# A change to a kernel

A Trainium2 kernel in raw Bass. Each change is traced through the code before it is run; then its result is given, and at the end why.

## The inputs

From the reference program:

~~~python
D_MODEL = 1024
BATCH = 1
SEQ = 512
DEPTH = 2
MEM_LEN = 256
D_FF = 2816
CONV_CH = 256
CONV_W = 31
SC_CH = 256
SC_W = 3
N_HEADS = 8
HEAD_DIM = 64
ATT_W = N_HEADS * HEAD_DIM
IDX_HEADS = 4
IDX_DIM = 64
TOPK_MAX = 256
Q_BLOCK = 128
ROPE_THETA = 10000.0
XA_HEADS = 4
XA_DIM = D_MODEL // XA_HEADS
MIX_W = CONV_CH + SC_CH + ATT_W
SPLIT_SIZES = (CONV_CH, CONV_CH,
               SC_CH, SC_CH, SC_CH,
               ATT_W, ATT_W, ATT_W,
               IDX_HEADS * IDX_DIM, IDX_DIM, IDX_HEADS)
N_IN = sum(SPLIT_SIZES)
SPLIT_POINTS = tuple(int(v) for v in np.cumsum(SPLIT_SIZES)[:-1])
IDX_SCALE = (IDX_HEADS ** -0.5) * (IDX_DIM ** -0.5)
RET_HEADS = 4
RET_QK_DIM = 64
RET_V_DIM = 128
RET_CHUNK = 128
DIFF_HEADS = 4
DIFF_HEAD_DIM = 64
DIFF_V_DIM = 2 * DIFF_HEAD_DIM
FFN_HIDDEN = ((int(math.ceil(8 * D_MODEL / 3)) + 255) // 256) * 256
NORM_EPS = 1e-6
RET_Q_W = RET_HEADS * RET_QK_DIM
RET_V_W = RET_HEADS * RET_V_DIM
DIFF_V_W = DIFF_HEADS * DIFF_V_DIM
def setup_inputs(seed=0):
    out = dict(first_inputs(seed))
    for name, value in second_inputs(seed + 1).items():
        if name != "x":
            out[name + "_2"] = value
    return out
def setup_inputs(seed=0):
    import zlib
    import numpy as np
    out = dict(_drawn_inputs(seed))
    spreads = {}
    factors = {'ffn1_norm': 3.291,
     'conf_ln_g': 4.903,
     'conf_ln_b': 4.841,
     'xa_norm': 8.0,
     'mem_norm': 8.0,
     'ffn2_norm': 5.337,
     'final_norm': 3.314,
     'ret_norm_2': 17.005,
     'diff_norm_2': 12.894,
     'ffn_norm_2': 2.979,
     'final_norm_2': 8.119}
    for name, (base, spread) in spreads.items():
        noise = np.random.default_rng([zlib.crc32(name.encode()), seed]).standard_normal(out[name].shape)
        drawn = base * np.exp(spread * noise) if base else spread * noise
        out[name] = __import__('jax').numpy.asarray(drawn.astype(out[name].dtype))
    for name, factor in factors.items():
        out[name] = (out[name] * factor).astype(out[name].dtype)
    return out
~~~

## The kernel

This version passes the check below. Parts that the changes do not touch are left out, as marked.

~~~python
import math
from contextlib import ExitStack, contextmanager
import numpy as np
import concourse.bass as bass
from concourse import mybir
F32 = mybir.dt.float32
F32R = mybir.dt.float32r
I32 = mybir.dt.int32
ACT = mybir.ActivationFunctionType
ALU = mybir.AluOpType
AX_X = mybir.AxisListType.X
P = 128
S = 512
D = 1024
F = 2816
KT = D // P
NQ = S // P
# ... lines 18 to 23 stand in the diff
LN_EPS = 1e-5
TAPS, SC_TAPS = 31, 3
# ... lines 26 to 36 left out
G_FFN1, G_FINAL, G_MIX, G_XA, G_MEM, G_FFN2, G_ATTN2, G_FINAL2, G_FFNN2 = 0, 16, 24, 40, 56, 72, 88, 104, 112
G_DW, G_DWB = 128, 252
G_JOINT = 280
# ... lines 40 to 52 left out
R_SLOTS = [12, 13, 14, 15, 18, 19, 20, 21]
R_HEADS = {16: (0, 1), 22: (2, 3)}
# ... lines 55 to 60 stand in the diff
O_WQ = O_OUT + 8
O_KV = O_WQ + 8
O_WO = O_KV + 16
O_FFN2 = O_WO + 8
N_L1 = O_FFN2 + N_FFN
O2_OUT = 24
O2_FFN = O2_OUT + 8
# ... lines 68 to 104 left out
class At:
    def __init__(self, base, i=0):
        self.base, self.i = base, i
        self.slot, self.no, self.turn = base % RING, base + 4 * i, base // RING + i
    def plus(self, c):
        return At(self.base + c, self.i)
def swapped(n, c):
    return c if (n - c % 2) % RING < 3 else c ^ 1
class Chain:
    def __init__(self, sem):
        self.sem, self.base, self.k = sem, 0, 0
    def done(self, eng, ins):
        ins.then_inc(self.sem, 1)
        self.k += 1
        eng.wait_ge(self.sem, self.base + self.k)
    @contextmanager
    def loop(self, eng, start, end, per):
        base, k = self.base, self.k
        with eng.Fori(start, end) as i:
            self.base = base + (i - start) * per
            yield i
            assert self.k == k + per, f"per should be {self.k - k}"
        self.base, self.k = base, k + per * (end - start)
def two_blocks(nc, A, out):
    ctx = ExitStack()
    with ctx:
        def sb(name, shape, dt=F32):
            return ctx.enter_context(nc.sbuf_tensor(name, shape, dt))
        def sem(name):
            return ctx.enter_context(nc.semaphore(name))
        x = sb("x", [P, KT * S])
        raw = sb("raw", [P, RING, CH])
        w_hi, w_lo = sb("w_hi", [P, RING, CH], F32R), sb("w_lo", [P, RING, CH], F32R)
        const = sb("const", [P, C_N])
        par = sb("par", [P, G_N])
# ... lines 140 to 146 stand in the diff
        spare = sb("spare", [P, 4 * KT * S])
        U_HI, U_LO, H_HI = 0, KT, 2 * KT
        bank = [ctx.enter_context(nc.psum_tensor(f"bank{i}", [P, S], F32)) for i in range(8)]
# ... lines 150 to 157 left out
        def view(at, n):
            return mem[:, at:at + n]
        def tile(t, k, n=1):
            if isinstance(k, int):
                return t[:, k * S:(k + n) * S]
            return t[:, bass.ds(k * S, n * S)]
        def col(k):
            return par[:, k:k + 1] if isinstance(k, int) else par[:, bass.ds(k, 1)]
        def f32(ap):
            return ap.bitcast(F32)
# ... lines 168 to 170 left out
        y_buf = [view(13572, S), view(14084, S)]
        square, diag = y_buf
        last_square = view(15108, S)
        rope_t = view(14596, S)
# ... lines 175 to 180 stand in the diff
        def pair_of(i):
            return early_s[i] if i < 3 else pair_s[i % 4]
        px = [tile(spare, U_HI + 4 + i)[:, 0:MEM] for i in range(4)]
        q_t, k_t, v_t = view(0, 2048), view(2048, 2048), view(4096, 2048)
        work = [view(6144 + WTILES[t], P * (t + 1)) for t in range(NQ)]
# ... lines 186 to 242 left out
        raw_in = [sem(f"raw_in{i}") for i in range(RING)]
# ... lines 244 to 247 left out
        rounded = sem("rounded")
        split = sem("split")
# ... lines 250 to 255 stand in the diff
        x_set, x_tr = sem("x_set"), sem("x_tr")
        par_tr, par_set, tab_set, pool_set = sem("par_tr"), sem("par_set"), sem("tab_set"), sem("pool_set")
        tab_sin, lam_exp = sem("tab_sin"), sem("lam_exp")
        f_tanh, f_prod, f_rounded, f_ready = sem("f_tanh"), sem("f_prod"), sem("f_rounded"), sem("f_ready")
# ... lines 260 to 288 left out
        block = ctx.enter_context(nc.Block())
        @block.sync
        def _(sp_e):
            def load(p, w, l, k0, kn, c, width=P):
                sp_e.wait_ge(split, p.no + 1)
# ... lines 294 to 307 stand in the diff
                with sp_e.Fori(0, chunks // 4) as i:
                    for j in range(4):
                        load(At(n + j, i), W[name], l, 0, KT, (i * 4 + (first + (swapped(n + j, j) if values else j))) * P)
            sp_e.dma_start(const[:, 0:2 * P], A["consts"][:, 0:2 * P]).then_inc(first_in, 16)
            sp_e.dma_start(par_in[0:2 * KT, 0:P], A["ffn1_norm"].rearrange("l (i c) -> (l i) c", c=P)).then_inc(first_in, 16)
            for t in range(NQ):
                sp_e.dma_start(x_in[:, t * D:(t + 1) * D], A["x"][0, t * P:(t + 1) * P, :]).then_inc(x_landed[t], 16)
# ... lines 315 to 318 left out
            sp_e.wait_ge(pool_set, 1)
# ... lines 320 to 323 left out
            for name, t, r in rows:
# ... lines 325 to 331 left out
                sp_e.dma_start(par_in[r:r + src.shape[0], t * P:(t + 1) * P], src).then_inc(par_in_set, 16)
            sp_e.dma_start(pos_i, A["positions"].to_broadcast([P, S])).then_inc(setup_in, 16)
            for i, name in enumerate(("lambda_q1_2", "lambda_k1_2", "lambda_q2_2", "lambda_k2_2")):
                sp_e.dma_start(lam_in[:, i * P:(i + 1) * P],
                               A[name].rearrange("(o l) d -> o (l d)", o=1).to_broadcast([P, P])).then_inc(setup_in, 16)
# ... lines 337 to 343 stand in the diff
                    if c == 9:
                        sp_e.wait_ge(roped, ROPES * l + 1)
                        sp_e.dma_start(k_idx[64:P, :], k_idx[0:64, :]).then_inc(k_low, 16)
                load_plain(n + O_OUT, l, "w_out", 8)
                sp_e.wait_ge(o_ready, PV1 * l + 4)
                sp_e.dma_start(mem_in.rearrange("p (t d) -> p t d", t=2),
                               A["mem"][0].rearrange("(t p) d -> p t d", p=P)).then_inc(mem_landed, 16)
                load_plain(n + O_WQ, l, "xa_wq", 8)
# ... lines 352 to 364 stand in the diff
            sp_e.wait_ge(stored, 16 * NQ)
        @block.tensor
        def _(pe):
            mm = nc.tensor.matmul
            def chunk(p, rhs_hi, rhs_lo, kn=KT, last=None, n=S, ks=None, order=None, to=None, after=None):
                order = order or range(kn)
                ks = ks or order
                if ks[0] == order[0]:
                    pe.wait_ge(split, p.no + RING + 1)
                    if after is None:
                        pe.wait_ge(taken, p.no + 1)
                    elif after is not FREE:
                        pe.wait_ge(taken, after + RING + 1)
# ... lines 378 to 387 left out
                if ks[-1] == order[-1]:
                    ins.then_inc(tiles, 1)
# ... lines 390 to 401 left out
            def spread(q):
                pe.wait_ge(stat_diag, q + 1)
                mm(bank[7][:, :], ones, diag, start=True, stop=True).then_inc(stat_bc, 1)
            def first_two(p, q, j, **kw):
# ... lines 406 to 408 left out
                chunk(p, u_hi, u_lo, last=last if j == 0 else None)
                if j == 0 and q and q != 8:
# ... lines 411 to 416 stand in the diff
                    pe.wait_ge(x_set, 16 + k - 1)
# ... lines 418 to 420 left out
            def ffn(n, q, f, end=False):
                for g, (f0, fn) in enumerate(F_GROUPS):
                    if g == 0:
                        if not q:
                            for k in range(KT):
                                pe.wait_ge(u_ready, k + 1)
                                chunk(At(n), u_hi, u_lo, ks=range(k, k + 1))
                        for j in range(0 if q else 1, 4):
                            if not q:
                                pe.wait_ge(x_set, j + 1)
                            first_two(At(n + j), q, j)
                            if not q and j == 1:
                                pe.wait_ge(x_set, KT)
                                pe.wait_ge(par_in_set, 16 * 15)
                                for t in range(3):
                                    ins = nc.tensor.transpose(bank[6][:, t * P:(t + 1) * P], par_in[:, t * P:(t + 1) * P], ident)
                                ins.then_inc(par_tr, 1)
# ... lines 438 to 445 stand in the diff
                        for k in range(KT):
                            chunk(At(n + k), h_hi, h_lo, kn=fn, last=(f_ready, F_TILES * f + (f0 + fn)) if k == 0 else None)
                            if k >= 2:
                                result_transpose(k - 2)
                        result_transpose(6)
                        stat(12)
                        result_transpose(7)
                        continue
                    with pe.Fori(0, 2) as i:
                        for j in range(4):
                            chunk(At(n + j, i), h_hi, h_lo, kn=fn,
                                  last=(f_ready, F_TILES * f + (f0 + fn)) if j == 0 else None)
                    n = n + 8
# ... lines 459 to 470 left out
            def values(p, hi, lo, blocks, outs, last, n=S, after=None):
                if blocks[0] == 0:
                    pe.wait_ge(split, p.no + RING + 2)
                    if after is None:
                        pe.wait_ge(taken, p.no + 2)
# ... lines 476 to 813 left out
        def _(act):
            a = nc.scalar.activation
            chain = Chain(chain_a)
            def round_weights(p, ahead=RING):
                act.wait_ge(raw_in[p.slot], (p.turn + (1 + ahead // 4)) * 16)
                if ahead:
                    act.wait_ge(tiles, p.no + 1)
                a(w_hi[:, p.slot, :], raw[:, p.slot, :], ACT.Copy).then_inc(rounded, 1)
            def finish(q, k, gain):
                a(tile(u_hi, k), tile(x, k), ACT.Copy, scale=col(gain)).then_inc(u_rounded, 1)
            def keep_rstd(q):
                act.wait_ge(stat_bc, q + 1)
                a(rstd[:, :], bank[7][:, :], ACT.Copy).then_inc(rstd_set, 1)
# ... lines 827 to 833 stand in the diff
                        act.wait_ge(taken, p.no + RING + 1)
                        a(tanh_t, gate_t, ACT.Tanh, scale=0.5).then_inc(f_tanh, 1)
# ... lines 836 to 844 stand in the diff
                        act.wait_ge(taken, n + RING + 1)
# ... lines 846 to 857 stand in the diff
                        step(p, more)
                        if end:
                            act.wait_ge(taken, p.no + RING + 1)
                            finish(q + 1, k, gain + k)
                        if end and joint:
                            a(tile(j_sq, k), tile(x, k), ACT.Square, scale=col(G_FINAL + k)).then_inc(j_squared, 1)
                    if end and not more:
                        for k in range(KT):
                            step(At(n + k), k < 4)
                            act.wait_ge(taken, n + k + RING + 1)
                            a(tile(z_in, k), tile(x, k), ACT.Copy, scale=col(gain + k)).then_inc(z_rounded, 1)
                        continue
                    with act.Fori(0, 2) as i:
                        for j in range(4):
                            down(At(n + j, i), i * 4 + j, True)
                    n = n + 8
            def plain_finish(n, q, gain):
                with act.Fori(0, 2) as i:
                    for j in range(4):
                        step(At(n + j, i))
                        act.wait_ge(taken, At(n + j, i).no + RING + 1)
                        finish(q, i * 4 + j, i * 4 + (gain + j))
            def values_stored(v0, n, c, dst, scales, to=None, more=True):
                p = At(n - c % 2)
                if c % 2:
                    act.wait_ge(tiles, p.no + 2)
                else:
                    act.wait_ge(v_mm, v0 + c // 2 + 1)
                for t in (2,) if c % 2 else (0, 1):
                    at = t * S + c // 2 * 2 * P
                    a(dst[:, at:at + 2 * P], block_at(p, t, to), ACT.Copy, scale=scales[:, t:t + 1]).then_inc(v_set, 1)
# ... lines 889 to 891 left out
            def keep_x(k):
                act.wait_ge(u_ready, k + 1)
                a(tile(x, k), bank[X_BANK[k]][:, :], ACT.Copy).then_inc(x_set, 1)
            round_weights(At(0), 0)
            act.wait_ge(par_set, 1)
            for k in range(KT):
                act.wait_ge(x_tr, k + 1)
                a(tile(u_hi, k), bank[X_BANK[k]][:, :], ACT.Copy, scale=col(G_FFN1 + k)).then_inc(u_rounded, 1)
# ... lines 900 to 911 left out
            act.wait_ge(par_set, 2)
# ... lines 913 to 917 left out
            a(sin_t[:, :], cos_t[:, :], ACT.Sin, scale=0.5)
            a(cos_half, cos_t[:, :], ACT.Sin, scale=0.5, bias=half_pi).then_inc(tab_sin, 1)
# ... lines 920 to 926 stand in the diff
                    a(work[t], work[t], ACT.Relu, scale=1e-8, bias=big).then_inc(masked, 1)
                for c in range(C_V2 + 1):
                    if c < C_V:
                        step(At(n0 + c))
# ... lines 931 to 945 left out
                    if C_Q <= p < C_V:
# ... lines 947 to 949 left out
                        if p >= C_Q + 2:
                            act.wait_ge(taken, n0 + p - 2 + RING + 1)
# ... lines 952 to 954 left out
                    if c in (C_AG, C_AG + 1):
                        act.wait_ge(taken, n0 + c + RING + 1)
                        a(y_buf[c % 2], y_buf[c % 2], ACT.Tanh, scale=0.5).then_inc(a_tanh, 1)
# ... lines 958 to 1047 left out
                for g in range(4):
                    p = At(L + O_KV + 8 + 2 * g)
                    act.wait_ge(tiles, p.no + 2)
                    a(vm[:, g * MEM:(g + 1) * MEM], bank[p.slot][:, 0:MEM], ACT.Copy).then_inc(v_set, 1)
# ... lines 1052 to 1055 left out
                for i in range(16 + LAG + 4):
                    n = i - LAG
                    if 0 <= n < 16:
# ... lines 1059 to 1062 left out
                        a(ptx[h % 2].rearrange("p (j n) -> p j n", j=2)[:, :, t * P:(t + 1) * P],
                          bank[T_BANK[n % 2]][:, 0:2 * P].rearrange("p (j n) -> p j n", n=P), ACT.Copy).then_inc(t_set, 1)
# ... lines 1065 to 1070 left out
                    if i in (8, 9):
                        step(p.plus(i - 8))
                    if n >= 4 and (n - 4) % 4 == 3:
                        h = (n - 4) // 4
                        act.wait_ge(pv_mm, PVMM1 * l + 4 + h + 1)
# ... lines 1076 to 1082 stand in the diff
                q, v0 = 8 + 2 * l, 4 + 4 * l
                s0, t0, pv0, o0 = 2 * SCORES1 + 16 * l, 2 * TRANS1 + 16 * l, 2 * PVMM1 + 16 * l, 2 * PV1 + 4 * l
                token_scale = inv if l else j_inv
                def decays(e):
                    if e:
                        act.wait_ge(r_dec, 8 * l + 4)
                    for x_ in range(2):
                        a(decay_t[x_], const[:, C_DEC:C_DEC + S], ACT.Exp, scale=LOG_GAMMA[2 * e + x_]).then_inc(dec_set, 1)
# ... lines 1091 to 1098 left out
                def d_copy(i):
# ... lines 1100 to 1102 left out
                    a(d_pt[i % 4], bank[6][:, 0:P * (i % 4 + 1)], ACT.Copy).then_inc(t_set, 1)
# ... lines 1104 to 1118 left out
                for c in range(24):
# ... lines 1120 to 1146 left out
                    if i >= 7 and i % 4 == 3:
                        h = (i - 7) // 4
                        act.wait_ge(d_tr, 4 * l + h + 1)
                        a(tile(h_hi, 4 + h), bank[6][:, :], ACT.Copy, scale=col(G_DIF + l)).then_inc(o_rounded, 1)
# ... lines 1151 to 1156 left out
                    if R_G <= c:
                        act.wait_ge(taken, L + c + RING + 1)
                        a(tanh_g[c % 2], gate_s[c - R_G], ACT.Tanh, scale=0.5).then_inc(g_tanh, 1)
# ... lines 1160 to 1165 left out
                    if c in VALUES2 and c % 2:
                        step(At(L + c - 1))
                        step(At(L + c))
                r_round(1)
                for h in (2, 3):
                    r_copy(h)
# ... lines 1172 to 1178 stand in the diff
                yt = y_out[:, t * D:(t + 1) * D]
                a(yt, yt, ACT.Copy, scale=inv[:, t:t + 1]).then_inc(y_scaled[t], 1)
        @block.vector
        def _(v):
            tt, ts, stt = nc.vector.tensor_tensor, nc.vector.tensor_scalar, nc.vector.scalar_tensor_tensor
            chain = Chain(chain_v)
            def rest_of_weights(p, ahead=RING):
                v.wait_ge(rounded, p.no + ahead + 1)
                tt(w_lo[:, p.slot, :], raw[:, p.slot, :], f32(w_hi[:, p.slot, :]), ALU.subtract).then_inc(split, 1)
            def rest(dst_hi, dst_lo, src, scale, e):
                stt(dst_lo, src, scale, f32(dst_hi), ALU.mult, ALU.subtract).then_inc(e, 1)
            def scaled(dst, p, factor=1.0, src=None):
                v.wait_ge(tiles, p.no + 1)
                stt(dst, (src or bank[p.slot])[:, :], factor, rstd[:, :], ALU.mult, ALU.mult).then_inc(taken, 1)
            def values_taken(v0, n, c, dst, scales, to=None, more=True):
                p, at = At(n - 1), 3 * S + c // 2 * 2 * P
                v.wait_ge(tiles, p.no + 2)
                v.wait_ge(v_set, v0 + c // 2 * 3 + 3)
                ts(dst[:, at:at + 2 * P], block_at(p, 3, to), scales[:, 3:4], None, ALU.mult).then_inc(taken, 2)
# ... lines 1198 to 1204 left out
            def norm_scale(q):
# ... lines 1206 to 1214 left out
                if q == 8:
                    chain.done(v, tt(j_inv, j_inv, inv, ALU.mult))
                make_diag(j_inv if q == 8 else inv, diag, stat_diag)
                if q == 8:
                    make_diag(inv, j_diag, j_diag_set)
# ... lines 1220 to 1225 stand in the diff
            def result(k):
                v.wait_ge(x_tr, 8 + k + 1)
                nc.vector.tensor_copy(y_out.rearrange("p (t d) -> p t d", t=NQ)[:, :, k * P:(k + 1) * P],
                                      bank[4 + k % 2][:, :].rearrange("p (t n) -> p t n", n=P)).then_inc(x_set, 1)
            def ffn(n, q, f, gain, factor, more=True):
                for g, (f0, fn) in enumerate(F_GROUPS):
                    def gate(p, f_at):
                        if f_at is not None:
                            v.wait_ge(f_ready, F_TILES * f + (f_at - 1) + 1)
                        v.wait_ge(tiles, p.no + 1)
                        tt(gate_t, bank[p.slot][:, :], rstd[:, :], ALU.mult).then_inc(taken, 1)
                    def up(p, f_at, h_at):
                        v.wait_ge(tiles, p.no + 1)
                        tt(up_t, bank[p.slot][:, :], rstd[:, :], ALU.mult).then_inc(taken, 1)
                        v.wait_ge(f_tanh, F_TILES * f + f_at + 1)
                        chain.done(v, stt(gate_t, tanh_t, 1.0, gate_t, ALU.add, ALU.mult))
                        tt(gate_t, gate_t, up_t, ALU.mult).then_inc(f_prod, 1)
# ... lines 1243 to 1248 stand in the diff
                            norm_scale(q)
                        v.wait_ge(rstd_set, q + 1)
                        gate(At(n), None)
                        up(At(n + 1), 0, 0)
                        rest_of_weights(At(n + 2))
# ... lines 1254 to 1265 stand in the diff
                        for k in range(KT):
                            residual(At(n + k), k, factor)
                            if k < 4:
                                rest_of_weights(At(n + k))
                            if k == KT - 1:
                                v.wait_ge(taken, n + k + RING + 1)
                                tt(last_square, tile(x, k), tile(x, k), ALU.mult).then_inc(last_squared, 1)
# ... lines 1273 to 1284 left out
            def plain_finish(n, q, gain):
                with v.Fori(0, 2) as i:
                    for j in range(4):
                        residual(At(n + j, i), i * 4 + j, 1.0)
                        rest_of_weights(At(n + j, i))
                        finish(q, i * 4 + j, i * 4 + (gain + j))
            def normalise(i, p, s_at):
                v.wait_ge(p_exp, s_at + 1)
                chain.done(v, nc.vector.reciprocal(row_inv[i % 4], row_sum[i % 4]))
# ... lines 1294 to 1299 stand in the diff
            rest_of_weights(At(0), 0)
            for k in range(KT):
                v.wait_ge(u_rounded, k + 1)
                rest(tile(u_hi, k), tile(u_lo, k), bank[X_BANK[k]][:, :], col(G_FFN1 + k), u_ready)
# ... lines 1304 to 1306 left out
            ts(var, var, 1.0 / D, EPS, ALU.mult, ALU.add).then_inc(stat_var, 1)
# ... lines 1308 to 1317 left out
            ins.then_inc(par_set, 1)
# ... lines 1319 to 1324 left out
            stt(cos_t[:, :], turns, -TWO_PI[2], ang, ALU.mult, ALU.add).then_inc(tab_set, 1)
# ... lines 1326 to 1582 left out
            for l in range(2):
# ... lines 1584 to 1614 left out
                def d_normalise(i):
                    b = i % 4
                    p0, p1 = d_s[b]
# ... lines 1618 to 1635 left out
                def gate(h):
                    v.wait_ge(g_tanh, 4 * l + h + 1)
                    chain.done(v, stt(gate_s[h], tanh_g[h % 2], 1.0, gate_s[h], ALU.add, ALU.mult))
# ... lines 1639 to 1710 left out
        def _(pool):
            tt, ts = nc.gpsimd.tensor_tensor, nc.gpsimd.tensor_scalar
            chain = Chain(chain_p)
            def add_square(k):
                chain.done(pool, tt(square, tile(x, k), tile(x, k), ALU.mult))
                tt(sumsq, sumsq, square, ALU.add).then_inc(sq_sum, 1)
            def clear_sum():
                chain.done(pool, nc.gpsimd.memset(sumsq, 0.0))
            def squares(n, q):
                pool.wait_ge(taken, n + RING + 1)
# ... lines 1721 to 1723 left out
                with chain.loop(pool, 0, 2, 8 if q == 8 else 4) as i:
                    for j in range(4):
# ... lines 1726 to 1728 left out
                        pool.wait_ge(taken, At(n + j, i).no + RING + 1)
# ... lines 1730 to 1733 left out
            def norm_inv(q):
                pool.wait_ge(stat_var, q + 1)
# ... lines 1736 to 1741 stand in the diff
            nc.gpsimd.memset(big, BIG).then_inc(pool_set, 1)
            pool.wait_ge(pool_set, 3)
            norm_inv(0)
# ... lines 1745 to 1750 stand in the diff
                for i in range(2):
                    ins = nc.gpsimd.memset(a_pad[i][:, 0:PAD], 0.0)
                ins.then_inc(pads, 1)
                for c in range(4, N_IN1):
                    for n in taps_at(c):
# ... lines 1756 to 1760 left out
                        tt(conv[n % 2], conv[n % 2], tap_t[n % 4], ALU.add).then_inc(tap_added, 1)
                pool.wait_ge(taken, n0 + C_Q + RING)
                pool.wait_ge(tap_added, ADDED * (l + 1))
                for c in range(2):
# ... lines 1765 to 1769 left out
                    tt(yb_t[c], yb_t[c], b_gate[c], ALU.mult).then_inc(y_made, 1)
                    pool.wait_ge(y_made, 2 * l + c + 1)
                for c in range(2):
                    pool.wait_ge(ln_cent, 2 * l + c + 1)
                    tt(y_buf[c], conv[c], conv[c], ALU.mult).then_inc(ln_sq, 1)
                pool.wait_ge(ln_v, l + 1)
                tt(ln_inv, ln_var, minus_half[:, 0:NQ], ALU.pow).then_inc(ln_i, 1)
                squares(L + O_OUT, 4 * l + 2)
                norm_inv(4 * l + 2)
                pool.wait_ge(mem_sq, 2 * l + 2)
                chain.done(pool, ts(mem_var, mem_var, 1.0 / D, EPS, ALU.mult, ALU.add))
# ... lines 1781 to 1786 stand in the diff
                L = L2_AT[l]
                turned = from_slot(L + O2_OUT)
                if l:
                    norm_inv(8 + 2 * l)
                def power(var_, c, ready, count, e):
                    pool.wait_ge(ready, count)
                    tt(var_[:, c], var_[:, c], minus_half[:, c], ALU.pow).then_inc(e, 1)
# ... lines 1794 to 1797 left out
                    power(d_var, slice(4 * h, 4 * h + 4), d_var_set, 4 * l + h + 1, d_inv_set)
# ... lines 1799 to 1804 stand in the diff
                    clear_sum()
                    for k in range(KT - 1):
                        pool.wait_ge(taken, n + k + RING + 1)
# ... lines 1808 to 1813 left out
INPUTS = [
    "x", "mem", "positions", "ffn1_norm", "ffn1_w_gate", "ffn1_w_up", "ffn1_w_down", "mix_norm", "w_in", "conf_dw",
    "conf_dw_b", "conf_ln_g", "conf_ln_b", "sc_dw", "w_out", "xa_norm", "mem_norm", "xa_wq", "xa_wkv", "xa_wo",
    "ffn2_norm", "ffn2_w_gate", "ffn2_w_up", "ffn2_w_down", "final_norm", "attn_norm_2", "w_in_2", "ret_norm_2",
    "lambda_q1_2", "lambda_k1_2", "lambda_q2_2", "lambda_k2_2", "diff_norm_2", "w_out_2", "ffn_norm_2",
    "w_gate_2", "w_up_2", "w_down_2", "final_norm_2",
]
# ... lines 1821 to 1827 stand in the diff
           for name, a in arrays.items()}
# ... lines 1829 to 1832 left out
~~~

## The check

Each version is built for the chip and then run in the instruction-level simulator with its race detector on. The run must end, and the outputs must be finite and agree with the reference within bounds. A version can fail by a data race, a semaphore race, a deadlock, NaN or inf, wrong values, a read of memory that it has not written, or a refusal by the build. The simulator fills memory that was never written with NaN and refuses most reads of bytes that still belong to an earlier tile.

## Change 1, to the kernel above

~~~diff
--- before.py
+++ after.py
@@ -18,6 +18,8 @@
 MEM = 256
 RING = 4
 CH = KT * P
+HC = CH // 2
+HS = S // 2
 BIG = 1e30
 TAKEN = -3e38
 EPS = 1e-6
@@ -55,6 +57,11 @@
 R_BACK = {20: (0, 1)}
 F_GROUPS = [(0, 8), (8, 8), (16, 6)]
 F_TILES = F // P
+FAST = {3: 0, 4: 1, 7: 2, 9: 3, 11: 4}
+FAST_PAIRS = 10
+FAST_AT = [-1, 3, 7, 10]
+S1, S3, S2, S4 = range(4)
+T1, T3, T2, T4 = range(4)
 N_FFN = 2 * F_TILES + KT * len(F_GROUPS)
 O_MIX = N_FFN
 O_OUT = O_MIX + len(IN1)
@@ -140,7 +147,13 @@
         cos_t, sin_t = sb("cos_t", [P, S]), sb("sin_t", [P, S])
         rstd = sb("rstd", [P, S])
         small = sb("small", [P, 128])
+        with ExitStack() as operands:
+            before_t = operands.enter_context(nc.sbuf_tensor("before_t", [P, 5 * S], F32))
+            t_hi, t_lo = (operands.enter_context(nc.sbuf_tensor(n, [P, 4, KT // 2, HS], F32R)) for n in ("t_hi", "t_lo"))
         mem = sb("mem", [P, 16140])
+        with ExitStack() as operands:
+            sum_hi, sum_lo = (operands.enter_context(nc.sbuf_tensor(n, [P, 4 * HC], F32R)) for n in ("sum_hi", "sum_lo"))
+        sums = sb("sums", [P, 8 * HC])
         with ExitStack() as operands:
             u_hi, u_lo, h_hi, h_lo = (
                 operands.enter_context(nc.sbuf_tensor(n, [P, KT * S], F32R)) for n in ("u_hi", "u_lo", "h_hi", "h_lo"))
@@ -175,6 +188,11 @@
         sumsq = rope_t
         conv = [view(15108, S), view(15620, S)]
         gate_t, tanh_t, up_t = view(0, S), view(S, S), view(2 * S, S)
+        kept, part_2, part_3 = view(3 * S, S), view(4 * S, HS), view(4 * S + HS, HS)
+        w_sum = view(10752, 4 * HC)
+        u_half = sums.rearrange("p (k s n) -> p k s n", s=2, n=HS)
+        t_sum = [u_half[:, 0:4, 0, :], u_half[:, 0:4, 1, :], u_half[:, 4:8, 1, :], u_half[:, 4:8, 0, :]]
+        t_sign = [1.0, 1.0, -1.0, 1.0]
         pair_s = [[tile(spare, U_HI + 2 * b + i) for i in range(2)] for b in range(4)]
         early_s = [[spare[:, S * k + at:S * k + at + P * (i + 1)] for k, at in to]
                    for i, to in enumerate((((H_HI, 0), (H_HI, P)), ((H_HI + 1, 0), (H_HI + 1, 2 * P)), ((3 * KT, 0), (3 * KT + 1, 0))))]
@@ -250,6 +268,9 @@
         tiles = sem("tiles")
         taken = sem("taken")
         u_rounded, u_ready = sem("u_rounded"), sem("u_ready")
+        t_src, t_made, t_rounded, t_split = sem("t_src"), sem("t_made"), sem("t_rounded"), sem("t_split")
+        s_made, s_rounded, s_split = sem("s_made"), sem("s_rounded"), sem("s_split")
+        w_mm, w_kept = sem("w_mm"), sem("w_kept")
         sq_sum, last_squared = sem("sq_sum"), sem("last_squared")
         stat_mm, stat_var, stat_inv, stat_diag, stat_bc, rstd_set = (
             sem(n) for n in ("stat_mm", "stat_var", "stat_inv", "stat_diag", "stat_bc", "rstd_set"))
@@ -294,14 +315,18 @@
                 dst = raw[:, p.slot, 0:kn * P].rearrange("p (k n) -> p k n", n=P)[:, :, 0:width]
                 cols = slice(c, c + width) if isinstance(c, int) else bass.ds(c, width)
                 sp_e.dma_start(dst, w[l, :, k0:k0 + kn, cols]).then_inc(raw_in[p.slot], 16)
-            def load_ffn(n, l, gate, up, down, ahead=0):
-                for f0, fn in F_GROUPS:
-                    with sp_e.Fori(0 if f0 else ahead, fn // 2) as i:
+            def load_ffn(n, l, gate, up, down, ahead=0, fast=None):
+                for g, (f0, fn) in enumerate(F_GROUPS):
+                    for i in range(0 if f0 else ahead, fn // 2):
                         for j in range(4):
+                            if j == 2 and fast is not None:
+                                sp_e.wait_ge(s_made, i + 2 + FAST_PAIRS * fast + FAST_AT[g])
                             load(At(n + j, i), W[up if j % 2 else gate], l, 0, KT, (i * 2 + (f0 + j // 2)) * P)
                     n = n + 2 * fn
                     with sp_e.Fori(0, 2) as i:
                         for j in range(4):
+                            if j == 2 and fast is not None:
+                                sp_e.wait_ge(s_made, 2 + FAST_PAIRS * fast + FAST_AT[g + 1])
                             load(At(n + j, i), W[down], l, f0, fn, (i * 4 + j) * P)
                     n = n + 8
             def load_plain(n, l, name, chunks, first=0, values=False):
@@ -337,7 +362,7 @@
             sp_e.dma_start(const[:, 2 * P:C_N], A["consts"][:, 2 * P:C_N]).then_inc(setup_in, 16)
             for l in range(2):
                 n = L1_AT[l]
-                load_ffn(n, l, "ffn1_w_gate", "ffn1_w_up", "ffn1_w_down", ahead=1 - l)
+                load_ffn(n, l, "ffn1_w_gate", "ffn1_w_up", "ffn1_w_down", ahead=1 - l, fast=FAST.get(4 * l))
                 for c in range(N_IN1):
                     first, width = IN1[c if c < C_V else C_V + swapped(n + O_MIX + c, c - C_V)]
                     load(At(n + O_MIX + c), W["w_in"], l, 0, KT, first, width)
@@ -352,13 +377,13 @@
                 load_plain(n + O_KV, l, "xa_wkv", 8)
                 load_plain(n + O_KV + 8, l, "xa_wkv", 8, first=8, values=True)
                 load_plain(n + O_WO, l, "xa_wo", 8)
-                load_ffn(n + O_FFN2, l, "ffn2_w_gate", "ffn2_w_up", "ffn2_w_down")
+                load_ffn(n + O_FFN2, l, "ffn2_w_gate", "ffn2_w_up", "ffn2_w_down", fast=FAST[4 * l + 3])
             for l in range(2):
                 n = L2_AT[l]
                 for c in range(24):
                     load(At(n + c), W["w_in_2"], l, 0, KT, IN2[c] * P)
                 load_plain(n + O2_OUT, l, "w_out_2", 8)
-                load_ffn(n + O2_FFN, l, "w_gate_2", "w_up_2", "w_down_2")
+                load_ffn(n + O2_FFN, l, "w_gate_2", "w_up_2", "w_down_2", fast=FAST[9 + 2 * l])
             for t in (0, 2, 1, 3):
                 sp_e.wait_ge(y_scaled[t], 1)
                 sp_e.dma_start(out[0, t * P:(t + 1) * P, :], y_out[:, t * D:(t + 1) * D]).then_inc(stored, 16)
@@ -411,6 +436,40 @@
                     stat(q)
                 if j == 1 and q and q != 8:
                     spread(q)
+            def product(o, w, rhs):
+                for k in range(KT // 2):
+                    (wh, wl), (rh, rl) = w(k), rhs(k)
+                    mm(o, wh, rh, start=k == 0, stop=False)
+                    mm(o, wh, rl, start=False, stop=False)
+                    ins = mm(o, wl, rh, start=False, stop=k == KT // 2 - 1)
+                return ins
+            def fast_pair(p, m, fast):
+                p1 = p.plus(1)
+                m1, m5 = bank[p.slot][:, 0:HS], bank[p.slot][:, HS:S]
+                m2, m3 = bank[p1.slot][:, 0:HS], bank[p1.slot][:, HS:S]
+                m6, m7 = bank[RING][:, 0:HS], bank[RING][:, HS:S]
+                m4 = bank[RING + 1][:, 0:HS]
+                def plain_w(slot, half):
+                    return lambda k: tuple(w[:, slot, half * HC + k * P:half * HC + (k + 1) * P] for w in (w_hi, w_lo))
+                def summed_w(j):
+                    return lambda k: tuple(w[:, j * HC + k * P:j * HC + (k + 1) * P] for w in (sum_hi, sum_lo))
+                def plain_u(half, tokens):
+                    return lambda k: tuple(u[:, (4 * half + k) * S + tokens * HS:(4 * half + k) * S + (tokens + 1) * HS]
+                                           for u in (u_hi, u_lo))
+                def summed_u(j):
+                    return lambda k: (t_hi[:, j, k, :], t_lo[:, j, k, :])
+                pe.wait_ge(split, p.no + RING + 1)
+                pe.wait_ge(taken, p1.no + 1)
+                product(m1, plain_w(p.slot, 0), plain_u(0, 0))
+                product(m2, plain_w(p.slot, 1), plain_u(1, 0)).then_inc(tiles, 1)
+                pe.wait_ge(t_split, 4 * (fast + 1))
+                pe.wait_ge(s_split, m + 2)
+                product(m5, summed_w(S1), summed_u(T1)).then_inc(w_mm, 1)
+                product(m6, summed_w(S2), summed_u(T2)).then_inc(w_mm, 1)
+                product(m3, summed_w(S4), plain_u(1, 1)).then_inc(w_mm, 1)
+                product(m7, summed_w(S3), summed_u(T3)).then_inc(w_mm, 1)
+                pe.wait_ge(split, p1.no + RING + 1)
+                product(m4, plain_w(p1.slot, 1), summed_u(T4)).then_inc(tiles, 1)
             def result_transpose(k):
                 pe.wait_ge(z_rounded, k + 1)
                 if k >= 2:
@@ -438,8 +497,10 @@
                             if not q and j == 2:
                                 spread(0)
                     with pe.Fori(1 if g == 0 else 0, fn // 2) as i:
-                        for j in range(4):
+                        for j in range(2 if q in FAST else 4):
                             chunk(At(n + j, i), u_hi, u_lo)
+                        if q in FAST:
+                            fast_pair(At(n + 2, i), i + (FAST_PAIRS * FAST[q] + FAST_AT[g]), FAST[q])
                     n = n + 2 * fn
                     pe.wait_ge(f_ready, F_TILES * f + f0 + fn - 2)
                     if end and g == len(F_GROUPS) - 1:
@@ -827,7 +888,15 @@
             def step(p, more=True):
                 if more:
                     round_weights(p)
-            def ffn(n, q, f, gain, more=True, joint=False):
+            def plain_sources(q, gain):
+                for k in range(KT):
+                    ins = a(tile(sums, k), tile(x, k), ACT.Copy, scale=col(gain + k))
+                ins.then_inc(t_src, 1)
+            def round_summed(q, j):
+                act.wait_ge(t_made, 4 * FAST[q] + j + 1)
+                a(t_hi[:, j], t_sum[j], ACT.Copy, scale=t_sign[j]).then_inc(t_rounded, 1)
+            def ffn(n, q, f, gain, more=True, joint=False, own=None):
+                fast = FAST.get(q)
                 for g, (f0, fn) in enumerate(F_GROUPS):
                     def pair(p, f_at, h_at):
                         step(p)
@@ -836,9 +905,31 @@
                         step(p.plus(1))
                         act.wait_ge(f_prod, F_TILES * f + f_at + 1)
                         a(tile(h_hi, h_at), gate_t, ACT.Copy).then_inc(f_rounded, 1)
+                    def fast_pairs(p, m, f_at, h_at):
+                        q2, q3 = p.plus(2), p.plus(3)
+                        act.wait_ge(t_split, 4 * (fast + 1))
+                        act.wait_ge(s_made, m + 3)
+                        act.wait_ge(w_mm, m * 4 + 4)
+                        a(sum_hi[:, :], w_sum, ACT.Copy).then_inc(s_rounded, 1)
+                        step(p)
+                        act.wait_ge(taken, p.no + RING + 1)
+                        a(tanh_t, gate_t, ACT.Tanh, scale=0.5).then_inc(f_tanh, 1)
+                        step(p.plus(1))
+                        act.wait_ge(f_prod, F_TILES * f + f_at + 1)
+                        a(tile(h_hi, h_at), gate_t, ACT.Copy).then_inc(f_rounded, 1)
+                        step(q2)
+                        act.wait_ge(w_mm, m * 4 + 5)
+                        a(kept, bank[q2.slot][:, :], ACT.Copy).then_inc(w_kept, 1)
+                        act.wait_ge(taken, q2.no + RING + 1)
+                        a(tanh_t, gate_t, ACT.Tanh, scale=0.5).then_inc(f_tanh, 1)
+                        step(q3)
+                        act.wait_ge(f_prod, F_TILES * f + f_at + 2)
+                        a(tile(h_hi, h_at + 1), gate_t, ACT.Copy).then_inc(f_rounded, 1)
                     if g == 0:
                         if q:
                             step(At(n))
+                        if fast is not None:
+                            plain_sources(q, own)
                         step(At(n + 1))
                         if q:
                             keep_rstd(q)
@@ -846,12 +937,26 @@
                         a(tanh_t, gate_t, ACT.Tanh, scale=0.5).then_inc(f_tanh, 1)
                         act.wait_ge(f_prod, F_TILES * f + 1)
                         a(tile(h_hi, 0), gate_t, ACT.Copy).then_inc(f_rounded, 1)
-                        pair(At(n + 2), 1, 1)
-                        if not q:
-                            act.wait_ge(par_set, 3)
+                        if fast is None:
+                            pair(At(n + 2), 1, 1)
+                            if not q:
+                                act.wait_ge(par_set, 3)
+                        else:
+                            step(At(n + 2))
+                            act.wait_ge(taken, n + 2 + RING + 1)
+                            a(tanh_t, gate_t, ACT.Tanh, scale=0.5).then_inc(f_tanh, 1)
+                            for j in (T1, T3, T2):
+                                round_summed(q, j)
+                            step(At(n + 3))
+                            act.wait_ge(f_prod, F_TILES * f + 2)
+                            a(tile(h_hi, 1), gate_t, ACT.Copy).then_inc(f_rounded, 1)
+                            round_summed(q, T4)
                     with act.Fori(1 if g == 0 else 0, fn // 2) as i:
-                        for jj in range(2):
-                            pair(At(n + 2 * jj, i), i * 2 + (f0 + jj), i * 2 + jj)
+                        if fast is None:
+                            for jj in range(2):
+                                pair(At(n + 2 * jj, i), i * 2 + (f0 + jj), i * 2 + jj)
+                        else:
+                            fast_pairs(At(n, i), i + (FAST_PAIRS * fast + FAST_AT[g]), i * 2 + f0, i * 2)
                     n = n + 2 * fn
                     end = g == len(F_GROUPS) - 1
                     def down(p, k, more):
@@ -920,7 +1025,7 @@
             for l in range(2):
                 L = L1_AT[l]
                 turned = from_slot(L + O_OUT)
-                ffn(L, 4 * l, 2 * l, G_MIX + 8 * l)
+                ffn(L, 4 * l, 2 * l, G_MIX + 8 * l, own=G_FFN1 + 8 * l)
                 n0, q, r0 = L + O_MIX, 4 * l + 1, ROPES * l
                 def mask_of(t):
                     act.wait_ge(topped, 3 * l + t)
@@ -1076,7 +1181,7 @@
                         for d in range(2):
                             a(tile(h_hi, 2 * h + d), turned[(2 * h + d + 1) % 3][:, :], ACT.Copy).then_inc(o_rounded, 1)
                 plain_finish(L + O_WO, 4 * l + 3, G_FFN2 + 8 * l)
-                ffn(L + O_FFN2, 4 * l + 3, 2 * l + 1, G_JOINT if l else G_FFN1 + 8, joint=l == 1)
+                ffn(L + O_FFN2, 4 * l + 3, 2 * l + 1, G_JOINT if l else G_FFN1 + 8, joint=l == 1, own=G_FFN2 + 8 * l)
             for l in range(2):
                 L = L2_AT[l]
                 turned = from_slot(L + O2_OUT)
@@ -1172,7 +1277,7 @@
                 for h in (2, 3):
                     r_round(h)
                 plain_finish(L + O2_OUT, 9 + 2 * l, G_FFNN2 + 8 * l)
-                ffn(L + O2_FFN, 9 + 2 * l, 4 + l, G_ATTN2 + 8 * (l + 1), more=l == 0)
+                ffn(L + O2_FFN, 9 + 2 * l, 4 + l, G_ATTN2 + 8 * (l + 1), more=l == 0, own=G_FFNN2 + 8 * l)
             act.wait_ge(stat_inv, 13)
             act.wait_ge(x_set, 24)
             for t in range(2):
@@ -1220,6 +1325,12 @@
             def finish(q, k, gain):
                 v.wait_ge(u_rounded, k + 8 * q + 1)
                 rest(tile(u_hi, k), tile(u_lo, k), tile(x, k), col(gain), u_ready)
+            def rest_of_sums(m):
+                v.wait_ge(s_rounded, m + 1)
+                tt(sum_lo[:, :], w_sum, f32(sum_hi[:, :]), ALU.subtract).then_inc(s_split, 1)
+            def rest_of_summed(q, j):
+                v.wait_ge(t_rounded, 4 * FAST[q] + j + 1)
+                stt(t_lo[:, j], t_sum[j], t_sign[j], f32(t_hi[:, j]), ALU.mult, ALU.subtract).then_inc(t_split, 1)
             def residual(p, k, factor):
                 v.wait_ge(tiles, p.no + 1)
                 stt(tile(x, k), bank[p.slot][:, :], factor, tile(x, k), ALU.mult, ALU.add).then_inc(taken, 1)
@@ -1243,6 +1354,29 @@
                         rest_of_weights(p)
                         v.wait_ge(f_rounded, F_TILES * f + f_at + 1)
                         rest(tile(h_hi, h_at), tile(h_lo, h_at), gate_t, 1.0, f_ready)
+                    def fast_gate(p, m, f_at):
+                        v.wait_ge(w_kept, m + 1)
+                        v.wait_ge(w_mm, m * 4 + 6)
+                        tt(part_2, bank[RING][:, 0:HS], kept[:, 0:HS], ALU.add)
+                        v.wait_ge(f_ready, F_TILES * f + f_at)
+                        v.wait_ge(w_mm, m * 4 + 7)
+                        chain.done(v, tt(gate_t, bank[p.plus(1).slot][:, :], kept, ALU.add))
+                        chain.done(v, tt(gate_t[:, HS:S], gate_t[:, HS:S], part_2, ALU.add))
+                        tt(gate_t, gate_t, rstd[:, :], ALU.mult).then_inc(taken, 1)
+                    def fast_up(p, m, f_at, h_at):
+                        v.wait_ge(w_mm, m * 4 + 8)
+                        chain.done(v, tt(part_3, bank[RING][:, HS:S], part_2, ALU.add))
+                        stt(up_t[:, HS:S], part_3, -1.0, kept[:, HS:S], ALU.mult, ALU.subtract)
+                        v.wait_ge(tiles, p.no + 1)
+                        chain.done(v, stt(up_t[:, 0:HS], part_3, -1.0, bank[RING + 1][:, 0:HS], ALU.mult, ALU.subtract))
+                        tt(up_t, up_t, rstd[:, :], ALU.mult).then_inc(taken, 1)
+                        v.wait_ge(f_tanh, F_TILES * f + f_at + 1)
+                        chain.done(v, stt(gate_t, tanh_t, 1.0, gate_t, ALU.add, ALU.mult))
+                        tt(gate_t, gate_t, up_t, ALU.mult).then_inc(f_prod, 1)
+                        rest_of_weights(p)
+                        v.wait_ge(f_rounded, F_TILES * f + f_at + 1)
+                        rest(tile(h_hi, h_at), tile(h_lo, h_at), gate_t, 1.0, f_ready)
+                    fast = FAST.get(q)
                     if g == 0:
                         rest_of_weights(At(n))
                         if q:
@@ -1254,12 +1388,27 @@
                         gate(At(n + 2), 1)
                         if not q:
                             tables()
+                        if fast is not None:
+                            for j in (T1, T3, T2):
+                                rest_of_summed(q, j)
                         up(At(n + 3), 1, 1)
-                    with chain.loop(v, 1 if g == 0 else 0, fn // 2, 2) as i:
-                        for jj in range(2):
-                            rest_of_weights(At(n + 2 * jj, i))
-                            gate(At(n + 2 * jj, i), i * 2 + (f0 + jj))
-                            up(At(n + 2 * jj + 1, i), i * 2 + (f0 + jj), i * 2 + jj)
+                        if fast is not None:
+                            rest_of_summed(q, T4)
+                    with chain.loop(v, 1 if g == 0 else 0, fn // 2, 2 if fast is None else 6) as i:
+                        if fast is None:
+                            for jj in range(2):
+                                rest_of_weights(At(n + 2 * jj, i))
+                                gate(At(n + 2 * jj, i), i * 2 + (f0 + jj))
+                                up(At(n + 2 * jj + 1, i), i * 2 + (f0 + jj), i * 2 + jj)
+                        else:
+                            m = i + (FAST_PAIRS * fast + FAST_AT[g])
+                            gate(At(n, i), i * 2 + f0)
+                            rest_of_weights(At(n, i))
+                            rest_of_sums(m)
+                            up(At(n + 1, i), i * 2 + f0, i * 2)
+                            rest_of_weights(At(n + 2, i))
+                            fast_gate(At(n + 2, i), m, i * 2 + (f0 + 1))
+                            fast_up(At(n + 3, i), m, i * 2 + (f0 + 1), i * 2 + 1)
                     n = n + 2 * fn
                     end = g == len(F_GROUPS) - 1
                     if end and not more:
@@ -1294,6 +1443,9 @@
                 ts(p, p, row_inv[i % 4], None, ALU.mult).then_inc(p_norm, 1)
             v.sem_inc(split, RING)
             v.sem_inc(taken, RING)
+            v.sem_inc(s_made, 2)
+            v.sem_inc(s_split, 1)
+            v.sem_inc(w_mm, 4)
             v.wait_ge(par_tr, 1)
             nc.vector.tensor_copy(par[:, 0:2 * KT], bank[3][:, 0:2 * KT]).then_inc(par_set, 1)
             v.wait_ge(par_set, 1)
@@ -1736,6 +1888,34 @@
                 if q == 8:
                     chain.done(pool, tt(j_inv, j_var, minus_half[:, 0:NQ], ALU.pow))
                 tt(inv, var, minus_half[:, 0:NQ], ALU.pow).then_inc(stat_inv, 1)
+            def fast_sums(n, q):
+                fast = FAST[q]
+                pool.wait_ge(t_src, fast + 1)
+                b11, b12, b22, b21 = t_sum
+                ins = tt(b11, b11, b12, ALU.subtract)
+                ins.then_inc(t_made, 1)
+                pool.wait_ge(t_made, 4 * fast + 1)
+                tt(b12, b22, b12, ALU.subtract).then_inc(t_made, 1)
+                pool.wait_ge(t_made, 4 * fast + 2)
+                tt(b22, b22, b11, ALU.add).then_inc(t_made, 1)
+                pool.wait_ge(t_made, 4 * fast + 3)
+                tt(b21, b22, b21, ALU.subtract).then_inc(t_made, 1)
+                def part(j):
+                    return w_sum[:, j * HC:(j + 1) * HC]
+                for g, (f0, fn) in enumerate(F_GROUPS):
+                    with chain.loop(pool, 1 if g == 0 else 0, fn // 2, 2) as i:
+                        p, m = At(n + 2, i), i + (FAST_PAIRS * fast + FAST_AT[g])
+                        p1 = p.plus(1)
+                        a11, a12 = raw[:, p.slot, 0:HC], raw[:, p.slot, HC:CH]
+                        a21, a22 = raw[:, p1.slot, 0:HC], raw[:, p1.slot, HC:CH]
+                        pool.wait_ge(s_split, m + 1)
+                        pool.wait_ge(raw_in[p.slot], (p.turn + 1) * 16)
+                        pool.wait_ge(raw_in[p1.slot], (p1.turn + 1) * 16)
+                        tt(part(S3), a11, a21, ALU.add)
+                        chain.done(pool, tt(part(S1), a21, a22, ALU.add))
+                        chain.done(pool, tt(part(S2), part(S1), a11, ALU.add))
+                        tt(part(S4), part(S2), a12, ALU.add).then_inc(s_made, 1)
+                    n = n + 2 * fn + 8
             nc.gpsimd.memset(par_in[:, 2 * P:3 * P], 0.0).then_inc(pool_set, 1)
             nc.gpsimd.memset(minus_half, -0.5).then_inc(pool_set, 1)
             nc.gpsimd.memset(half_pi, math.pi / 2).then_inc(pool_set, 1)
@@ -1745,6 +1925,8 @@
             for l in range(2):
                 L = L1_AT[l]
                 turned = from_slot(L + O_OUT)
+                if l:
+                    fast_sums(L, 4)
                 squares(L + N_FFN - 8, 4 * l + 1)
                 r0, n0 = ROPES * l, L + O_MIX
                 norm_inv(4 * l + 1)
@@ -1781,6 +1963,7 @@
                 tt(mem_inv, mem_var, minus_half[:, 0:2], ALU.pow).then_inc(mem_i, 1)
                 squares(L + O_WO, 4 * l + 3)
                 norm_inv(4 * l + 3)
+                fast_sums(L + O_FFN2, 4 * l + 3)
                 squares(L + O_FFN2 + N_FFN - 8, 4 * l + 4)
                 norm_inv(4 * l + 4)
             for l in range(2):
@@ -1799,6 +1982,7 @@
                 power(r_var, slice(8, 16), r_var_set, 2 * l + 2, r_inv_set)
                 squares(L + O2_OUT, 9 + 2 * l)
                 norm_inv(9 + 2 * l)
+                fast_sums(L + O2_FFN, 9 + 2 * l)
                 if l:
                     n = L + O2_FFN + N_FFN - 8
                     pool.wait_ge(taken, n + RING + 1)
@@ -1821,7 +2005,7 @@
 def kernel(**inputs):
     import concourse.bacc as bacc
     from concourse.bass_utils import run_bass_kernel_spmd as run
-    nc = bacc.Bacc("TRN2", target_bir_lowering=False, num_devices=1)
+    nc = bacc.Bacc("TRN2", target_bir_lowering=False, num_devices=1, dynamic_dma_scratch_size=256)
     arrays = {f"in_{name}": np.ascontiguousarray(inputs[name]) for name in INPUTS}
     arrays["in_consts"] = constants()
     aps = {name[3:]: nc.dram_tensor(name, a.shape, mybir.dt.from_np(a.dtype), kind="ExternalInput").ap()
~~~

### Trace

1. Hunks in order.
- Constants: `HC` = 512, `HS` = 256, `FAST`, `FAST_PAIRS` = 10, `FAST_AT`, S/T indices.
- SBUF: `before_t`, `t_hi`, `t_lo` aliased over `mem`; `sum_hi`, `sum_lo` aliased by new `sums` [P, 4096].
- Views `kept`, `part_2`, `part_3`, `w_sum` in `mem`; `t_sum` in `sums`.
- Nine new semaphores.
- Sync: gate/up loop unrolled, waits on `s_made`; callers pass `fast`.
- Tensor: `product`, `fast_pair` (banks p.slot, p1.slot, 4, 5).
- Scalar: `plain_sources`, `round_summed`, `fast_pairs`, `own`.
- Vector: `rest_of_sums`, `rest_of_summed`, `fast_gate`, `fast_up`, chain count 6, presets `s_made` 2, `s_split` 1, `w_mm` 4.
- GpSimd: `fast_sums` and three calls.
- Builder: `dynamic_dma_scratch_size=256`.

2. Does SBUF fit? Bytes per partition: `x` 16384, `raw`/`w_hi`/`w_lo` 49152, `cos_t`/`sin_t`/`rstd` 6144, `small` 512, `mem` 64560, `sums` 16384, `spare` 65536: 218672. The Trainium skill, "SBUF — State Buffer", gives 224 KiB active, 229376 bytes; less 256 of scratch leaves 10448 for `const` and `par`. `C_N` and `G_N` are left out, so the total cannot be formed.

3. Aliases. `before_t` takes 2560 floats, so `t_hi` lies over `mem` 2560..6655 and `t_lo` over 6656..10751; `w_sum` is 10752..12799. `kept` is 1536..2047, `part_2`/`part_3` 2048..2559. Nothing overlaps, and `y_buf` starts at 13572. `sum_hi` is `sums` floats 0..2047 (T1, T3 sources), `sum_lo` 2048..4095 (T2, T4 sources). ScalarE writes `sum_hi` after `t_split >= 4 * (fast + 1)`, when all four `rest_of_summed` reads have ended; `sum_lo` follows through `s_rounded`. In the next fast FFN `plain_sources` follows a whole mixer whose matmuls come after the last m7.

4. Pair index. Trips are 3, 4, 3; `FAST_AT` gives m = 0..2, 3..6, 7..9, plus 10 per FFN. Vector chain per trip: `up` 1, `fast_gate` 2, `fast_up` 3, total 6. GpSimd: 2. Both match.

5. Arithmetic. T1 = b11−b12, T3 = b22−b12, `b22` buffer = b22+b11−b12, rounded with −1 as T2; T4 = b22+b11−b12−b21. Gate low half m2+m1 = a12·b21+a11·b11. Gate high half m3+m5+m1+m6 with S1 = a21+a22, S2 = S1+a11, S4 = S2+a12: collecting on b11: S1+a11−S2 = 0; b12: −S1+S2 = a11; b22: S4−S2 = a12. Correct. `part_3` = m1+m6+m7, with b11: −S1, b12: S2−S3 = a22, b22: S3−S2 = −a22.

6. Correction check on the up half. Recount `part_3` on b12: m6 gives +S2, m7 gives −S3, S3 = a11+a21, so S2−S3 = a22; on b22 −a22; on b11 a11−S2 = −(a21+a22). Up high half = −part_3 − m5: b11: S1−S1 = 0; b12: −a22+S1 = a21; b22: a22. Correct. Up low half = −part_3 − m4, m4 = a22·T4: b11: a21+a22−a22 = a21; b12: −a22+a22 = 0; b22: 0; b21: +a22. Correct.

7. PSUM accumulation. m1 and m5 share a bank, each with `start=k == 0`, but m1's group is finished before m5 starts; the second start clears bits, not data. Same for m2/m3 and m6/m7 as values.

8. `raw` against the loads. Trip i loads chunk 4i+2 into the slot of pair i−1. The wait is `s_made >= i + 2 + 10*fast + FAST_AT[g]` = m+2; with preset 2, finishing pair m−1 gives m+2. For the down loads, g = 0 waits 2+3 = 5, reached after pair 2. Last: fast 0, g = 2 waits 12, after pair 9. GpSimd waits `raw_in >= (p.turn + 1) * 16`; `round_weights(At(0), 0)` uses (turn+1)·16 for chunk p itself, which agrees. The next overwrite is held by the Sync wait, so the count cannot run past.

9. `w_sum` and `sum_hi`. GpSimd at m waits `s_split >= m+1`: preset 1, so `rest_of_sums(m−1)` is done. ScalarE waits `s_made >= m+3` (pair m made) and `w_mm >= 4m+4` (m7 of pair m−1 done, the last reader of the sums). TensorE waits `s_split >= m+2`. `tt(part(S3), ...)` has no increment of its own; it precedes two chained waits on the same partitions and the S4 increment.

10. Deadlock, first trip, q = 3, i = 1, m = 0. Chunk n+6 is loaded after `split >= n+7` (chunk n+2 split, in VectorE's prologue before `rest_of_summed`; that line is left out in part) and `s_made >= 2`. ScalarE blocks on `s_made >= 3`, which needs only loads n+6, n+7; its `step(At(n + 2))` and `step(At(n + 3))` come earlier. VectorE's `gate(At(n, i))` needs a chunk already split. `rest_of_weights(At(n, i))` needs `step(p)`, which follows the `sum_hi` copy and needs load n+8, gated by `split` of n+4, already given. No cycle shows.

11. Bank p.slot. `w_mm` for pair m: m5 gives 4m+5, m6 4m+6, m3 4m+7, m7 4m+8. `kept` is copied after 4m+5; TensorE then writes banks 4, p1.slot, 5. Reuse waits on `taken`, given after `w_kept`. `kept` is rewritten after `step(q2)`, itself after `f_prod` of the next pair, later than `fast_up`. Closed.

12. Bank p1.slot. `taken >= p1.no + 1` frees it for m2; VectorE reads it after 4m+7, when m3 is complete, and TensorE does not touch it again in this pair.

13. Bank 5. m4 is read after `tiles >= p.no + 1` in `fast_up`; the next m4 and m6 follow `taken >= p1.no + 1`, which counts that `fast_up`. Ordered.

14. Bank 4: is the read of m6 apart from the write of m7? `m6, m7 = bank[RING][:, 0:HS], bank[RING][:, HS:S]`, one bank, all four quadrants. `fast_gate` runs `v.wait_ge(w_mm, m * 4 + 6)` then `tt(part_2, bank[RING][:, 0:HS], kept[:, 0:HS], ALU.add)`. The wait for 4m+7 comes only after that read, and 4m+8 only in `fast_up`. TensorE after m6 runs m3 (12 matmuls) and then `product(m7, ...)` into bank 4 with no wait between. For m = 0: VectorE reads at `w_mm >= 6`; TensorE writes the bank between 7 and 8. No semaphore orders the read before m7's first matmul, nor after its last. The read also waits on `w_kept` and `rest_of_weights(At(n + 2, i))`, so it can slip into the m7 window. The Trainium skill, "PSUM — Partial Sum Buffer", states that a TensorE write and a VectorE read on one bank and quadrant collide even at disjoint columns, and that guarding goes by bank, not address.

15. Small checks. `part_2` is written without a chain, and read two instructions later, after a completed chained wait on the instruction between. In `plain_sources` only the last copy increments `t_src`. Each new `tt`/`stt` has at most one PSUM input; GpSimd touches SBUF only. F32R operands are written under their own names before TensorE reads them. The bank 4/5 users before the FFN are left out.

16. Weighing. Arithmetic, counts and liveness close. Space cannot be summed, and a refusal would come first, but no printed line shows it. The unordered bank 4 pair of step 14 is present on every trip from m = 0 of q = 3, though the bytes are disjoint and overlap in time depends on the schedule. The forecast is a data race, a PSUM bank conflict on `bank[RING]`.

Verdict before the run: it fails with a data race (chance of passing: 45 in 100).

### Result

The version failed with a data race.

~~~text
PsumBankConflict: PSUM bank conflict (core 0): DVE READ(bank4) and the earlier PE WRITE(bank4) both use PSUM bank 4, partitions 0-31, and nothing orders them: the earlier instruction is PE instruction #3775 and engine DVE is only synchronized with PE instructions through #3751.
Prior Instruction I-5815 :  PE Matmult out=[dt.float32@bank4_set+256:[[512, 128], [1, 256]]] in=[dt.float32r@t_hi_set+1792:[[4096, 128], [1, 256]], dt.float32r@sum_lo_set+896:[[2048, 128], [1, 128]]] start_tensor_calc=False stop_tensor_calc=True tile_size=(128, 128) tile_position=(0, 0)  update:S[w_mm]++1
Current Instruction I-22766 : DVE TensorTensor wait:S[w_mm]>=R[DVE_tmp_22763] out=[dt.float32@mem_set+2048:[[16140, 128], [1, 256]]] in=[dt.float32@bank4_set:[[512, 128], [1, 256]], dt.float32@mem_set+1536:[[16140, 128], [1, 256]]] op=AluOpType.add 
~~~

## Trying a fix

Step 14 found this fault. The write, PE #3775, is the last matmul of m7 (`bank4_set+256`, `w_mm`++1). DVE knows PE only through #3751, 24 matmuls earlier: the end of m6. A repair must put the read of `bank[RING]` after m7, the wait for 4m+8.

~~~diff
--- before.py
+++ after.py
@@ -1357,5 +1357,5 @@
                     def fast_gate(p, m, f_at):
                         v.wait_ge(w_kept, m + 1)
-                        v.wait_ge(w_mm, m * 4 + 6)
+                        v.wait_ge(w_mm, m * 4 + 8)
                         tt(part_2, bank[RING][:, 0:HS], kept[:, 0:HS], ALU.add)
                         v.wait_ge(f_ready, F_TILES * f + f_at)
~~~

With 4m+8 reached, m6, m3 and m7 are complete, and the next write to bank 4 waits for the `taken` of `fast_up`. TensorE needs nothing from `fast_gate` to reach m7, so no cycle arises. The later wait for 4m+7 becomes redundant and harmless. Only m4 can still run, in bank 5. The remaining risk is a fault the first message hid, in left-out users of `mem` or the banks; it looks smaller than the odds of passing. Chance of passing: 77 in 100.

The patched version passed the check.

The run confirms that the read in `fast_gate` and m7 are now ordered; the patched version was not run on a chip. It cures the fault and keeps all seven products, giving up the overlap of the `part_2` sum with m3 and m7. The try's "must" is too strong: a bank of its own for m7 would also remove this pair, if one is free in the FFN, which the printed lines do not show. "Only m4 can still run" is false: the next trip's `chunk(At(n + j, i), u_hi, u_lo)` can too, in its own slots' banks.

## Why change 1 failed

The rule comes from the Trainium skill, "PSUM — Partial Sum Buffer": a TensorE write and a VectorE read of one bank and quadrant collide when they overlap in time, even at disjoint columns. Before the change each chunk of the loop had its slot's bank to itself: VectorE read it after `tiles`, and TensorE wrote it again after `taken`.

On a chip, an overlap in time gives status 1004 and wrong `part_2` values by that page (not run).

The trace in hindsight. The forecast was right. Step 14 decided it, naming the exact pair.

Step 10 has one false detail: "chunk n+2 split, in VectorE's prologue". With `ahead=RING`, `rest_of_weights(p)` splits chunk p+4. Chunk n+2 is therefore split by the call for n−2 in the preceding `plain_finish`; the prologue's `At(n + 2)` call splits n+6.

Step 3 also has a false detail: `plain_sources` does not always follow "a whole mixer". The FFN with q = 4 comes directly after the one with q = 3. There the order comes from `step(At(n))`, which waits on `tiles` for a chunk that TensorE runs after the last m7.

Steps 2 and 15 rested on left-out lines. The failing run already settles the space doubt of steps 2 and 16: the kernel was built. It also settles step 16's doubt about disjoint bytes: the detector reports by bank and quadrant. The patched version passed the whole check, so nothing in the left-out users of banks 4 and 5 failed there.

To carry over. When a change packs two matmul products into column halves of one PSUM bank, check that each VectorE or ScalarE access to that bank is ordered by a semaphore against every TensorE write to the same quadrants of it, not only against the write of the columns it touches.
